# A change to a kernel

A Trainium2 kernel in raw Bass. Each change is traced through the code before it is run; then its result is given, and at the end why.

## The inputs

From the reference program:

~~~python
D_MODEL = 1024
BATCH = 1
SEQ = 1024
DEPTH = 1
GRID_W = 64
CTX_LEN = 256
H_A = 8
KV_A = 2
G_A = H_A // KV_A
DH_A = 64
WINDOW = 128
BLOCK = 128
BAND = BLOCK + 2 * WINDOW
H_B = 8
NOPE_B = 64
ROPE_B = 32
V_B = 64
Q_RANK = 384
KV_RANK = 256
MLA_SCALE = (NOPE_B + ROPE_B) ** -0.5
W_QA = H_A * DH_A
W_KA = KV_A * DH_A
W_VA = KV_A * DH_A
IN_WIDTHS = (W_QA, W_KA, W_VA, Q_RANK, KV_RANK, ROPE_B)
IN_DIM = sum(IN_WIDTHS)
SPLIT_POINTS = tuple(int(v) for v in np.cumsum(IN_WIDTHS)[:-1])
MIX_DIM = H_A * DH_A + H_B * V_B
N_EXPERTS = 16
CAP_FACTOR = 2
D_FF = 512
ROPE_BASE = 10000.0
EPS = 1e-6
CHUNK = 64
GDN_HEADS = 4
GDN_DK = 128
GDN_DV = 128
GDN_CONV = 4
ATT_HEADS = 8
ATT_DH = 64
ATT_BAND = 9
REL_CLIP = 128
D_FF_2 = 2816
FFN_CONV = 3
KEY_A = GDN_HEADS * GDN_DK
VAL_A = GDN_HEADS * GDN_DV
WIDTH_B = ATT_HEADS * ATT_DH
IN_SIZES = (KEY_A, KEY_A, VAL_A, VAL_A, GDN_HEADS, GDN_HEADS,
            WIDTH_B, WIDTH_B, WIDTH_B, D_MODEL, D_MODEL)
D_IN = sum(IN_SIZES)
def setup_inputs(seed=0):
    out = dict(first_inputs(seed))
    for name, value in second_inputs(seed + 1).items():
        if name != "x":
            out[name + "_2"] = value
    return out
def setup_inputs(seed=0):
    import zlib
    import numpy as np
    out = dict(_drawn_inputs(seed))
    spreads = {}
    factors = {'ctx': 2.696,
     'b_mod': 6.66,
     'norm_attn': 8.0,
     'norm_ffn': 6.896,
     'sink': 8.0,
     'q_norm': 8.0,
     'kv_norm': 8.0,
     'w_q_up': 2.856,
     'norm_mix_w_2': 4.714,
     'gdn_norm_w_2': 7.558,
     'norm_ffn_w_2': 13.36,
     'conv_ffn_b_2': 14.256,
     'norm_final_w_2': 7.48,
     'rel_bias_2': 3.419}
    for name, (base, spread) in spreads.items():
        noise = np.random.default_rng([zlib.crc32(name.encode()), seed]).standard_normal(out[name].shape)
        drawn = base * np.exp(spread * noise) if base else spread * noise
        out[name] = __import__('jax').numpy.asarray(drawn.astype(out[name].dtype))
    for name, factor in factors.items():
        out[name] = (out[name] * factor).astype(out[name].dtype)
    return out
~~~

## The kernel

This version passes the check below. Parts that the changes do not touch are left out, as marked.

~~~python
import numpy as np
import concourse.bass as bass
from concourse import mybir
F32 = mybir.dt.float32
BF16 = mybir.dt.bfloat16
U32 = mybir.dt.uint32
I32 = mybir.dt.int32
ALU = mybir.AluOpType
ACT = mybir.ActivationFunctionType
AX = mybir.AxisListType
P = 128
D = 1024
KD = D // P
SEQ, CTX = 1024, 256
NT, NC = SEQ // P, CTX // P
NK = NT + NC
BANK = 512
# ... lines 18 to 24 left out
W_Q, W_K, W_V, W_CKV, W_KR, W_CQ = 0, 512, 640, 768, 1024, 1056
W_IN = 1440
NE, CAP, FF = 16, 128, 512
KF = FF // P
GH, GDK = 4, 128
CHUNK = 64
# ... lines 31 to 34 left out
class Chain:
    def __init__(self, eng, sem):
        self.eng, self.sem, self.n = eng, sem, 0
    def put(self, ins):
        ins.then_inc(self.sem, 1)
        self.n += 1
# ... lines 41 to 45 left out
class Core:
    def __init__(self, nc):
        self.nc = nc
        self.ps = nc.alloc_psum_tensor("banks", [P, 8 * BANK], F32)
# ... lines 50 to 52 left out
    def sem(self, name):
        self.mine.append(self.nc.alloc_semaphore(name))
        return self.mine[-1]
# ... lines 56 to 61 left out
    def area(self, name, at, *shape, dtype=F32, parts=P):
        n = int(np.prod(shape)) * (2 if dtype == BF16 else 4) // 4
        assert at + n <= self.words, (name, at, n, self.words)
        return self.nc.alloc_sbuf_tensor_at(name, [parts, *shape], dtype, offset=self.base + 4 * at)
    def bank(self, b, n=BANK):
        return self.ps[:, BANK * b:BANK * b + n]
def transpose_groups(c, name, groups, ident):
    nc = c.nc
    tp, by_act, by_dve = (c.sem(f"{name}_{x}") for x in ("transposed", "out_act", "out_dve"))
# ... lines 71 to 104 left out
        last = nc.tensor.matmul(out[32 * (q % 4):32 * (q % 4) + 32, :], silu[:, q, :], w[:, q, :], start=q < 4, stop=q >= 4, skip_group_check=True)
    return last
def first_rows(c, k, d, x, later_x, ring, part):
    nc = c.nc
    cond_in, early_in, wm_in = c.sem("cond_in"), c.sem("constants_in"), [c.sem(f"wmod_in{i}") for i in range(4)]
    cleared, silu, sums, copied, columns, link, scales = (c.sem(f"mod_{s}") for s in ("cleared", "silu", "sums", "copied", "columns", "link", "scales"))
    squared, rooted, inverted, normed, turned, by_act, by_dve = (
        c.sem(f"rows_{s}") for s in ("squared", "rooted", "inverted", "normed", "turned", "by_act", "by_dve"))
    with nc.Block(no_gpsimd_drain=True) as block:
# ... lines 114 to 149 left out
        def _(pe):
# ... lines 151 to 155 left out
            for m in range(16):
                pe.wait_ge(copied, m // 4 + 1)
                last = nc.tensor.matmul(c.bank(4)[:, 2 * m:2 * m + 2], part[:, m // 4, P * (m % 4):P * (m % 4) + P], k.pick[:, :], start=True, stop=True,
                                        skip_group_check=True)
# ... lines 160 to 191 left out
def project_in(c, k, d, x, junk, slab, parts, ones):
    nc = c.nc
    wm_in, summed, picked, mod_done, ones_made, slab_link = (c.sem(f"side_mod_{s}") for s in ("w_in", "summed", "picked", "done", "ones", "link"))
    FIRST, LAST_SLAB = 4, 10
    mm, vec, copied, sq, scaled, sd, rs, link, turn = (c.sem(f"in_{s}") for s in
                                                       ("product", "rotated", "copied", "squares", "scaled", "root", "recip", "banks", "link"))
    squared, rooted, inverted, normed, turned, by_act, by_dve = (
        c.sem(f"late_rows_{s}") for s in ("squared", "rooted", "inverted", "normed", "turned", "by_act", "by_dve"))
# ... lines 200 to 213 left out
    with nc.Block(no_gpsimd_drain=True) as block:
# ... lines 215 to 228 left out
        def _(pe):
# ... lines 230 to 238 left out
            def side_pick(s):
# ... lines 240 to 247 left out
                if s < 8:
                    for j in range(4):
                        last = nc.tensor.matmul(c.bank(7)[:, 2 * j:2 * j + 2], part[:, P * j:P * j + P], ones[:, 0:2], start=True, stop=True,
                                                skip_group_check=True)
# ... lines 252 to 254 left out
            for t in range(NK):
# ... lines 256 to 260 left out
                cuts = [(0, 0, 512), (1, 512, 1024), (2, 1024, W_IN)] if t < NT else [(1, 512, 1024), (2, 1024, W_CQ)]
# ... lines 262 to 277 left out
        def _(dve):
# ... lines 279 to 322 left out
            def turned_out(slot):
                i = 2 * slot + 1
                dve.wait_ge(turned, i + 1)
                scale, shift = factors(i)
                nc.vector.tensor_scalar(target(i), bank_of(i), scale, shift, ALU.mult, ALU.add).then_inc(by_dve, 1)
            normed_rows(4, NT)
            for t in range(NK):
# ... lines 330 to 336 left out
                kr = k.kr_key[:, (t + NC) % NK, :]
# ... lines 338 to 340 left out
                if t < NT:
                    rotate(k.qk_tok[:, t, 0:512], c.ps[:, (t % 2) * SET:(t % 2) * SET + 512], k.tmp[:, 0:512], k.rope_a[:, t], 8, 16).then_inc(vec, 1)
                    dve.wait_ge(copied, t + 1)
                    rotate(k.qk_tok[:, t, 512:640], raw[:, 0:128], k.tmp[:, 512:640], k.rope_a[:, t], 2, 16).then_inc(vec, 1)
                    rotate(kr, raw[:, 512:544], k.tmp[:, 640:672], k.rope_b[:, t], 1, 8).then_inc(vec, 1)
                else:
                    dve.wait_ge(copied, t + 1)
                    nc.vector.tensor_copy(k.qk_tok[:, t, 512:640], raw[:, 0:128]).then_inc(vec, 1)
                    nc.vector.tensor_copy(kr, raw[:, 512:544]).then_inc(vec, 2)
# ... lines 350 to 356 left out
        def _(act):
# ... lines 358 to 365 left out
            def turned_out(slot):
                i = 2 * slot
                act.wait_ge(turned, i + 1)
                scale, shift = factors(i)
                nc.scalar.activation(target(i), bank_of(i), ACT.Identity, scale=scale, bias=shift).then_inc(by_act, 1)
            squares(4, NT)
            n_sq = 0
            for t in range(NK):
# ... lines 374 to 383 left out
                nc.scalar.activation(raw[:, 0:512], c.ps[:, base + 512:base + 1024], ACT.Identity).then_inc(link, 1)
                width = 416 if t < NT else 32
                nc.scalar.activation(raw[:, 512:512 + width], c.ps[:, base + 1024:base + 1024 + width], ACT.Identity).then_inc(copied, 1)
# ... lines 387 to 403 left out
def project_latent(c, k, kr4, q_rope):
    nc = c.nc
    made, rotated, spread, act_out, dve_out, link = (c.sem(f"up_{s}") for s in ("made", "rotated", "spread", "out_act", "out_dve", "link"))
# ... lines 407 to 411 left out
    first = NT // 2
    def bank(n):
        return c.bank(n % 8)
# ... lines 415 to 423 left out
    with nc.Block(no_gpsimd_drain=True) as block:
        @block.gpsimd
        def _(pool):
            nc.gpsimd.tensor_copy(kr4[:, :, :, :], k.kr_key[:, :, :].unsqueeze(2).to_broadcast([P, NK, 4, ROPE])).then_inc(spread, 1)
# ... lines 428 to 477 left out
        def _(dve):
            step = Chain(dve, link)
            def rotate(n, t):
# ... lines 481 to 489 left out
                for s in range(2):
                    step.put(nc.vector.tensor_tensor(o4[:, :, :, s, :], s4[:, :, :, 1 - s, :],
# ... lines 492 to 495 left out
            for n in range(first):
# ... lines 497 to 500 left out
            for n in range(first + 1, len(uses), 2):
# ... lines 502 to 512 left out
        self.tiles = len(values[0])
def attend_pairs(c, k, name, pairs, bufs, bias_in=None, before=None):
    nc = c.nc
    scored, apart, negmax, exped, sunk, inverted, evened, turned, out_act, out_dve, mixed, taken, link = (
        c.sem(f"{name}_{s}") for s in ("scored", "apart", "negmax", "exped", "sunk", "inverted", "evened", "turned", "out_act", "out_dve",
                                       "mixed", "taken", "link"))
    prob, probT, col, pre = bufs
    n = len(pairs)
    TURN, MIX = 5, 7
    pieces, of_pair, by = [], [], [0, 0]
    for s, pair in enumerate(pairs):
        mine = []
        for i, a in enumerate(range(0, 2 * pair.tiles, 4)):
# ... lines 526 to 534 left out
    def scores(u, e, a, m):
        at = begin(u) + e * pitch(u) + a
        return c.ps[:, at:at + m]
    def both(u):
        return c.ps[:, begin(u):begin(u) + 2 * pitch(u)].rearrange("p (e m) -> p e m", e=2)[:, :, 0:P * pairs[u].tiles]
# ... lines 540 to 543 left out
    def turn_bank(g, m):
        at = BANK * (TURN + pieces[g][5])
        return c.ps[:, at:at + m]
# ... lines 547 to 549 left out
    with nc.Block(no_gpsimd_drain=True) as block:
# ... lines 551 to 553 left out
        def _(pe):
            held = [0, 0]
            def turn(s):
                for g in of_pair[s]:
                    _, a, m, e, count, i = pieces[g]
                    pe.wait_ge(evened, 2 * s + 1 + (a + m - 1) // pairs[s].tiles)
                    if i < 2:
                        if held[i]:
                            pe.wait_ge(out_act, held[i])
# ... lines 563 to 567 left out
            for s in range(-2, n + 1):
                u = s + 2
                if u < n:
                    pair = pairs[u]
                    if u >= 2:
                        pe.wait_ge(exped if pre is None else negmax, 2 * (u - 1) if pre is None else u - 1)
                    shared_by = [e for e, a, _ in pair.keys if pair.tiles > 4 and (begin(u) + e * pitch(u) + a) // BANK in (1, 3)]
                    begun, i = set(), 0
                    for e, a, key in pair.keys:
                        m = key.shape[-1]
                        bank = (begin(u) + e * pitch(u) + a) // BANK
                        if pair.tiles > 4 and bank == 2 and u and bank not in begun:
                            pe.wait_ge(exped if pre is None else negmax, 2 * u - 1 if pre is None else u)
                        both_heads = pair.tiles > 4 and bank in (1, 3)
                        if both_heads and i and shared_by[i - 1] != e:
                            pe.wait_ge(apart, n_apart)
                        last = nc.tensor.matmul(scores(u, e, a, m), pair.q[e], key, start=bank not in begun, stop=True,
                                                skip_group_check=True)
                        begun.add(bank)
                        if both_heads:
                            i += 1
                            if i < len(shared_by) and shared_by[i] != e:
                                last.then_inc(apart, 1)
                                n_apart += 1
                    for e, a, mask in pair.masks:
                        last = nc.tensor.matmul(scores(u, e, a, P), k.ident_bf[:, :], mask, start=False, stop=True,
                                                skip_group_check=True)
                    last.then_inc(scored, 1)
                if s >= 1:
                    v = s - 1
                    for e, done in ((0, out_act), (1, out_dve)):
# ... lines 599 to 601 left out
                    if v:
                        pe.wait_ge(taken, v)
                    tiles = pairs[v].tiles
                    for j in range(tiles):
                        for e in range(2):
                            last = nc.tensor.matmul(product(v)[64 * e:64 * e + 64, :], pairs[v].values[e][j],
                                             probT[:, v % 2, P * (e * tiles + j):P * (e * tiles + j) + P],
                                             start=j == 0, stop=j == tiles - 1, skip_group_check=True)
                    last.then_inc(mixed, 1)
                if 0 <= s < n:
                    turn(s)
        def piece_out(eng, s, e, copy, done, which=(0, 1, 2)):
            for g in of_pair[s]:
                _, a, m, by_engine, _, i = pieces[g]
                if by_engine == e and i in which:
                    eng.wait_ge(turned, g + 1)
                    if s >= 2:
                        eng.wait_ge(mixed, s - 1)
                    copy(probT[:, s % 2, P * a:P * (a + m)], turn_bank(g, P * m)).then_inc(done, 1)
        @block.vector
        def _(dve):
            step = Chain(dve, link)
            def inverse(v):
                st = col[:, v % 4]
                dve.wait_ge(exped, 2 * (v + 1))
                if pairs[v].sink is not None:
                    dve.wait_ge(sunk, v + 1)
                    step(nc.vector.tensor_tensor(st[:, 2, :], st[:, 2, :], st[:, 4, :], ALU.add))
                nc.vector.reciprocal(st[:, 0, :], st[:, 2, :]).then_inc(inverted, 1)
            for s in range(-2, n + 1):
                u = s + 2
                if u < n:
                    pair, st = pairs[u], col[:, u % 4]
                    dve.wait_ge(scored, u + 1)
                    if u >= 4:
                        dve.wait_ge(evened, 2 * (u - 3))
                    if pre is None:
                        step(nc.vector.reduce_max(st[:, 0, :], both(u), AX.X, negate=True))
                        step(nc.vector.scalar_tensor_tensor(st[:, 1, :], pair.sink, -1.0, st[:, 0, :], ALU.mult, ALU.min))
                        nc.vector.tensor_tensor(st[:, 3, :], pair.sink, st[:, 1, :], ALU.add).then_inc(negmax, 1)
                    else:
                        if u == 0:
                            dve.wait_ge(bias_in, 16)
                        if u >= 2:
                            dve.wait_ge(exped, 2 * (u - 1))
                        m = P * pair.tiles
                        for e in range(2):
                            step.put(nc.vector.tensor_tensor_reduce(out=pre[:, u % 2, e, 0:m], in0=scores(u, e, 0, m), in1=pair.bias[e],
                                                                    scale=1.0, scalar=NEG, op0=ALU.add, op1=ALU.max,
                                                                    accum_out=st[:, 0, e:e + 1]))
                        step.wait()
                        nc.vector.tensor_scalar(st[:, 1, :], st[:, 0, :], -1.0, None, ALU.mult).then_inc(negmax, 1)
# ... lines 654 to 657 left out
                if s >= 1:
                    v = s - 1
                    dve.wait_ge(mixed, v + 1)
                    if s < n and len(of_pair[s]) == 3:
                        dve.wait_ge(turned, of_pair[s][2] + 1)
                    nc.vector.tensor_copy(pairs[v].out, product(v)).then_inc(taken, 1)
                if 0 <= s < n:
                    piece_out(dve, s, 1, nc.vector.tensor_copy, out_dve)
        @block.gpsimd
        def _(pool):
            for s, pair in enumerate(pairs):
                m = P * pair.tiles
                pool.wait_ge(inverted, s + 1)
                for e in range(2):
                    nc.gpsimd.tensor_tensor(prob[:, s % 3, e, 0:m], prob[:, s % 3, e, 0:m], col[:, s % 4, 0, e:e + 1].to_broadcast([P, m]),
                                            ALU.mult).then_inc(evened, 1)
        @block.scalar
        def _(act):
            def copied(s, i):
                piece_out(act, s, 0, lambda to, src: nc.scalar.activation(to, src, ACT.Identity), out_act, (i,))
            def exponents(u, e):
                m, st = P * pairs[u].tiles, col[:, u % 4]
                nc.scalar.activation(prob[:, u % 3, e, 0:m], scores(u, e, 0, m) if pre is None else pre[:, u % 2, e, 0:m],
                                     ACT.Exp, bias=st[:, 1, e:e + 1], accum_out=st[:, 2, e:e + 1]).then_inc(exped, 1)
            for s in range(-2, n):
# ... lines 683 to 685 left out
                if u < n:
                    pair, st = pairs[u], col[:, u % 4]
                    act.wait_ge(negmax, u + 1)
                    if pair.sink is not None:
                        nc.scalar.activation(st[:, 4, :], st[:, 3, :], ACT.Exp).then_inc(sunk, 1)
                    if u >= 3:
                        act.wait_ge(turned, of_pair[u - 3][-1] + 1)
                    exponents(u, order(u)[0])
                if s >= 0:
                    copied(s, 1)
                if u < n:
# ... lines 697 to 715 stand in the diff
        @block.sync
        def _(sp):
            sp.dma_start(k.w_out[0], d["w_out"][0]).then_inc(k.w_out_in[0], 16)
            sp.wait_ge(mixed, n // 2)
            sp.dma_start(k.w_out[1], d["w_out"][1]).then_inc(k.w_out_in[1], 16)
        @block.gpsimd
        def _(pool):
            pool.wait_ge(mixed, 4)
            for half in range(2):
                pool.wait_ge(k.w_out_in[half], 16)
                row = k.gate_a[:, BANK * half:BANK * half + BANK].unsqueeze(1).to_broadcast([P, 2, BANK])
                for q in range(0, KD, 2):
                    w = k.w_out[half][:, q:q + 2, :]
                    nc.gpsimd.tensor_tensor(w, w, row, ALU.mult).then_inc(k.w_out_gated, 1)
        @block.tensor
        def _(pe):
            def score(p):
                if p:
                    pe.wait_ge(exped, 2 * p)
                qn, qr = heads[p].q
                kn, kr = heads[p].keys
# ... lines 737 to 773 stand in the diff
                        last = nc.tensor.matmul(product()[64 * e:64 * e + 64, :], heads[p].values[e][j],
                                                probT[:, p % 2, P * (NK * e + j):P * (NK * e + j) + P], start=j == 0, stop=j == NK - 1,
                                                skip_group_check=True)
                last.then_inc(mixed, 1)
            score(0)
            for p in range(n):
                if p + 1 < n:
                    score(p + 1)
                turn(p, 0)
                turn(p, 1)
                if p:
                    mix(p - 1)
                turn(p, 2)
                turn(p, 3)
                turn(p, 4)
            mix(n - 1)
        @block.vector
# ... lines 791 to 799 stand in the diff
                step(nc.vector.reciprocal(st[:, 2, :], st[:, 1, :]))
# ... lines 801 to 806 stand in the diff
                nc.vector.tensor_copy(heads[p].out, product()).then_inc(taken, 1)
            maxima(0)
            even(0, 0)
            even(0, 1)
# ... lines 811 to 824 stand in the diff
            def exponents(p):
                if p >= 2:
                    act.wait_ge(turned, PIECES * (p - 1))
                for e in range(2):
                    act.wait_ge(negmax, 2 * p + e + 1)
                    nc.scalar.activation(prob[:, p % 2, e, :], scores(e), ACT.Exp, bias=col[:, p % 4, 0, e:e + 1],
                                         accum_out=col[:, p % 4, 1, e:e + 1]).then_inc(exped, 1)
            def turned_out(p, i):
                act.wait_ge(turned, PIECES * p + i + 1)
                if i == 0 and p >= 2:
                    act.wait_ge(mixed, p - 1)
                nc.scalar.activation(place(p, i), turn_bank(i), ACT.Identity).then_inc(out_act, 1)
# ... lines 837 to 845 stand in the diff
    g = lambda t: list(range(t, t + 4))
    F = k.F
    x_all, later_x = c.area("x_all", F, 4, D), c.area("x_later", F + 36096, 6, D)
    k.hT = c.area("hT", F + 10240, KD, SEQ)
    k.hcT = c.area("hcT", F + 18432, KD, CTX)
    k.w_in = [c.area(f"w_in{i}", F + 20480 + 4096 * i, KD, n) for i, n in enumerate((512, 512, W_IN - 1024))]
    k.junk = k.tmp
    k.w_in_in = [c.sem(f"w_in_in{i}") for i in range(3)]
    k.w_out_in = [c.kept_sem(f"w_out_in{i}") for i in range(2)]
    k.late_in = c.sem("late_constants_in")
    k.tile_in = [c.kept_sem(f"tile_in{t}") for t in range(NK)]
    k.up_in = {"q": c.sem("w_q_up_in"), "kv": c.sem("w_kv_up_in")}
    first_rows(c, k, d, x_all, later_x, c.area("wmod_ring", F + 32000, 3, KD, BANK), c.area("mod_parts", F + 44288, 4, BANK))
    k.qk_tok = c.area("qk_tok", F, NK, 640)
    k.lat_tok = c.area("lat_tok", F + 33024, NK, 640)
    k.kr_key = c.area("kr_key", F + 6400, NK, ROPE)
    k.v_a = c.area("v_a", F + 6720, NK, 128)
    k.raw = c.area("raw", F + 8000, 2, 928)
    k.lstat = c.area("lstat", F + 9856, 3, NK, 2)
# ... lines 865 to 867 left out
    k.kT_a = c.area("kT_a", F + 14336, NK * P)
    k.cqT = c.area("cqT", F + 20480, KQ, SEQ)
    k.ckvT = c.area("ckvT", F + 23552, KKV, NK * P)
# ... lines 871 to 888 left out
    bufs = (c.area("prob", F + 30464, 3, 2, 5 * P), c.area("probT", F + 34304, 2, 10 * P), c.area("softmax_columns", F + 36864, 4, 5, 2), None)
# ... lines 890 to 910 left out
                if hi > qt:
                    masks.append((e, CTX + P * (hi - lo), k.mask_next[:, :]))
            tiles = [0, 1] + [NC + t for t in range(lo, hi + 1)]
            pairs.append(Pair([k.qT_a[64 * e:64 * e + 64, j, P * qt:P * qt + P] for e in range(2)], keys,
                              [[k.v_a[:, t, 64 * e:64 * e + 64] for t in tiles] for e in range(2)],
                              k.OT[:, j, P * qt:P * qt + P], masks,
                              k.sink[:, :].rearrange("p (e j) -> p j e", e=2)[:, j, :]))
    attend_pairs(c, k, "window", pairs, bufs, before=up_weights)
    qT_and_w = c.area("qT_b_and_w_out", F + 30464, HB, SEQ)
# ... lines 920 to 926 stand in the diff
    k.w_out = [c.area("w_out0", F + 1024, KD, BANK)[:, :, :],
               qT_and_w[:, 0:HB // 2, :].rearrange("p h n -> p (h n)").rearrange("p (q n) -> p q n", n=BANK)]
    k.w_out_gated = c.kept_sem("w_out_gated")
    attend_latent(c, k, "latent", heads, bufs, d)
def mix_and_route(c, k, d):
    nc = c.nc
    product, first_out, combined, w_summed, rows_summed, squared, rooted, inverted, normed, turned, h_by_act, h_by_dve, logits = (
        c.sem(f"mix_{s}") for s in ("product", "first_out", "combined", "w_summed", "rows_summed", "squared", "rooted", "inverted", "normed",
                                    "turned", "h_by_act", "h_by_dve", "logits"))
    shifted, exped, soft, lists, ranked, listed, link = (
        c.sem(f"route_{s}") for s in ("shifted", "exped", "soft", "lists", "ranked", "listed", "link"))
# ... lines 938 to 947 left out
    B11, B12, B21, B22 = (k.w_out[half][:, 4 * low:4 * low + 4, :] for low in range(2) for half in range(2))
# ... lines 949 to 965 left out
    with nc.Block(no_gpsimd_drain=True) as block:
# ... lines 967 to 1016 left out
        def _(pe):
            def mix(p, m):
# ... lines 1019 to 1029 left out
                for q in range(4):
                    last = nc.tensor.matmul(c.bank(BANK_OF[m]), x[:, q, :], w[:, q, :], start=q == 0 and m != 2, stop=q == 3,
                                            skip_group_check=True)
                last.then_inc(product, 1)
            def turn(t):
# ... lines 1035 to 1038 left out
                for q in range(KD):
                    last = nc.tensor.transpose(c.ps[:, 4 * BANK + P * q:4 * BANK + P * q + P], xn[:, t % 4, P * q:P * q + P], k.ident[:, :])
                last.then_inc(turned, 1)
            def rate(t):
# ... lines 1043 to 1048 left out
                for q in range(KD):
                    last = nc.tensor.matmul(rated_rows(t)[32 * (q % 4):32 * (q % 4) + 32, :], k.w_router[:, q, :], h2T[:, t % 2, q, :],
                                            start=q < 4, stop=q >= 4, skip_group_check=True)
                last.then_inc(rated, 1)
            def pick(t):
                pe.wait_ge(rows_out, t + 1)
                nc.tensor.matmul(c.bank(6 + t // 4)[:, NE * (t % 4):NE * (t % 4) + NE], k.rated[:, t % 2, :], k.pick16[:, :], start=True, stop=True,
                                 skip_group_check=True).then_inc(logits, 1)
# ... lines 1057 to 1086 left out
            for j in range(4):
                last = nc.tensor.transpose(c.ps[0:32 + NE, 6 * BANK + P * j:6 * BANK + P * j + P], aff[:, j, :], k.ident[:, :])
# ... lines 1089 to 1099 left out
            for i, (at, src) in enumerate(((0, vals), (0, idxf), (32, rev[0]), (32, rev[1]))):
# ... lines 1101 to 1103 left out
        def _(act):
            def turned_out(t):
                act.wait_ge(turned, t + 1)
                if t >= 2:
                    act.wait_ge(rated, t - 1)
                for q in range(4):
                    last = nc.scalar.activation(h2T[:, t % 2, q, :], c.ps[:, 4 * BANK + P * q:4 * BANK + P * q + P], ACT.Identity,
                                                scale=k.scale_f[:, q:q + 1], bias=k.mod[:, 16 + q, 0:1])
                last.then_inc(h_by_act, 1)
            def exponents(b):
                act.wait_ge(shifted, b + 1)
                a = aff[:, :, 32 * b:32 * b + NE]
                nc.scalar.activation(a, a, ACT.Exp).then_inc(exped, 1)
# ... lines 1117 to 1154 left out
        def _(dve):
# ... lines 1156 to 1159 left out
            def turned_out(t):
                dve.wait_ge(turned, t + 1)
                if t >= 2:
                    dve.wait_ge(rated, t - 1)
                for q in range(4, 8):
                    last = nc.vector.tensor_scalar(h2T[:, t % 2, q, :], c.ps[:, 4 * BANK + P * q:4 * BANK + P * q + P], k.scale_f[:, q:q + 1],
                                                   k.mod[:, 16 + q, 0:1], ALU.mult, ALU.add)
                last.then_inc(h_by_dve, 1)
# ... lines 1168 to 1175 left out
            def soften(b, part):
# ... lines 1177 to 1185 left out
                else:
                    dve.wait_ge(exped, b + 1)
# ... lines 1188 to 1395 left out
def join_blocks(c, k, d, loads, x, xw, junk, stat, hT, w_z, w_ba, ring, ring_in, ba_rows, z, w_v, T, T3):
    nc = c.nc
    squared, weighed, weighed_sq, rooted, inverted, scaled, passed, rooted2, inverted2, normed, turned, by_act, by_dve = (
        c.sem(f"join_{s}") for s in ("squared", "weighed", "weighed_squared", "rooted", "inverted", "scaled", "passed", "rooted2", "inverted2",
                                     "normed", "turned", "by_act", "by_dve"))
# ... lines 1401 to 1405 left out
    with nc.Block(no_gpsimd_drain=True) as block:
# ... lines 1407 to 1430 left out
        def _(act):
# ... lines 1432 to 1439 left out
            def turned_out(t):
                act.wait_ge(turned, t + 1)
                for q in range(4):
                    last = nc.scalar.activation(hT[:, q, P * t:P * t + P], turned_at(t, q), ACT.Identity, scale=k.norm_mix[:, q:q + 1])
                last.then_inc(by_act, 1)
# ... lines 1445 to 1462 left out
            for t in range(NT):
                act.wait_ge(product, t + 1)
                nc.scalar.activation(z[:, t], c.bank(t % 4).rearrange("p (h n) -> p h n", h=GH), ACT.Silu).then_inc(copied, 1)
                if t == 5:
                    act.wait_ge(ba_made, 1)
                    nc.scalar.activation(ba_rows[:, :, :], c.ps[:, 4 * BANK:6 * BANK].rearrange("p (b n) -> p b n", b=2), ACT.Identity).then_inc(ba_out, 1)
# ... lines 1469 to 1472 left out
        def _(dve):
            def first(t):
# ... lines 1475 to 1491 left out
            def turned_out(t):
                dve.wait_ge(turned, t + 1)
                if t == 0:
                    dve.wait_ge(mix_in, 16)
                for q in range(4, KD):
                    last = nc.vector.tensor_scalar(hT[:, q, P * t:P * t + P], turned_at(t, q), k.norm_mix[:, q:q + 1], None, ALU.mult)
                last.then_inc(by_dve, 1)
# ... lines 1499 to 1569 left out
    nc, F = c.nc, k.F
# ... lines 1571 to 1573 left out
    at = F + 23552
# ... lines 1575 to 1610 left out
class Filler:
# ... lines 1612 to 1619 left out
        at = max(self.points.values(), default=0)
# ... lines 1621 to 1623 left out
    def multiply(self, pe, key):
        nc = self.c.nc
        while self.n < self.points[key]:
            f, half, q = self.n // 16, self.n // 8 % 2, self.n % 8
# ... lines 1628 to 1638 left out
    def copy_out(self, act, key):
        nc = self.c.nc
        while 8 * (self.out + 1) <= self.points[key]:
            u = self.out
            f, half = u // 2, u % 2
# ... lines 1644 to 1650 left out
            nc.scalar.activation(to, self.c.bank(6 + half), ACT.Identity, scale=self.k.qb_scale[:, f:f + 1]).then_inc(self.copied, 1)
# ... lines 1652 to 1659 left out
def delta_features(c, k, d, hT, w, w_in, qv, kT, v_tile, acc, u, sq, T, T3, S, part, rows, w_v):
# ... lines 1661 to 1679 left out
        flat, at = qv[:, :, :, :, :].rearrange("p h t r n -> p (h t r n)"), 2 * P * (NT * h + t0) - CHUNK
        last = 2 * P * (NT * h + NT - 1) + CHUNK
# ... lines 1682 to 1694 left out
        at = (2 * f + g) * K + K - 1 - j
        return k.conv_taps[:, at:at + 1]
    with nc.Block(no_gpsimd_drain=True) as block:
# ... lines 1698 to 1727 left out
        def _(pe):
            for f in range(N):
                pe.wait_ge(w_in[f % 2], 16 * (f // 2 + 1))
                for m in ORDER:
# ... lines 1732 to 1742 left out
                    for q in range(4):
                        last = nc.tensor.matmul(product(f, m), wt[:, q, :], x[:, q, :], start=q == 0 and m != 2, stop=q == 3,
                                                skip_group_check=True)
# ... lines 1746 to 1826 left out
def delta_tokens(c, k, d, hT, w_v, v, qv, kT, v_tile, kd, kbg, vb, rows, fill):
    nc = c.nc
    rows_link = c.sem("first_rows_link")
    linear, exped, logged, gated, sums, exponents, scaled = (c.sem(f"gates_{s}") for s in ("linear", "exp", "log", "gate", "sums", "exponents",
                                                                                          "scaled"))
    copied, turned, used, stored, link = (c.sem(f"tokens_{s}") for s in ("copied", "turned", "used", "stored", "link"))
    product = k.v_made
    G = k.gates
    T = NT * GH
    by_token = lambda x: x.rearrange("p (t h) -> p t h", h=GH)
    col = lambda r, t: G[:, r, GH * t:GH * t + GH].unsqueeze(2).to_broadcast([P, GH, P])
    hd = lambda x: x.rearrange("p (h n) -> p h n", h=GH)
    flat = qv[:, :, :, :, :].rearrange("p h t r n -> p (h t r n)")
    with nc.Block(no_gpsimd_drain=True) as block:
# ... lines 1841 to 1882 left out
        def _(act):
# ... lines 1884 to 1888 left out
            nc.scalar.activation(G[:, G_LOG:G_LOG + 2, :], G[:, G_MIN:G_MIN + 2, :], ACT.Exp).then_inc(exped, 1)
            act.wait_ge(exped, 1)
# ... lines 1891 to 1906 left out
        def _(dve):
# ... lines 1908 to 1932 left out
            for t in range(NT):
                dve.wait_ge(turned, t + 1)
                for to, b, r in ((kd, 2, G_KD), (kbg, 2, G_KBG), (vb, 3, G_BETA)):
                    nc.vector.tensor_tensor(to[:, t], hd(c.bank(b + 2 * (t % 2))), col(r, t), ALU.mult).then_inc(used, 1)
def decay_rows(nc, k, step, gtri, gK, gQ, t):
# ... lines 1938 to 1940 left out
    col = lambda r: g[:, r, GH * t:GH * t + GH].unsqueeze(2).to_broadcast([P, GH, CHUNK])
# ... lines 1942 to 1946 left out
def delta_inverse(c, k, qv, kT, kbg, vb, PT, w, fill, gates_turned):
    nc = c.nc
    spread, made, exps, exps_q, paired, at, placed, masked, one, base, t1, t1_out, z, sub, fin, uv_out, wt_out, link = (
        c.sem(f"inv_{s}") for s in ("spread", "made", "decay", "decay_q", "paired", "rows", "placed", "masked", "first", "base", "t1", "t1_out",
                                    "z", "sub", "final", "uv_out", "wt_out", "link"))
    gtri, gK, gQ, EK, EQ, LT, Lm, U, X, T = w
    LV, RING, C = 6, 4, CHUNK
    W = GH * C
    def bank(t, b, n=W):
        return c.bank(3 * (t % 2) + b, n)
# ... lines 1957 to 2117 left out
def delta_scan(c, k, qv, kd, PT, UV, S, Sg, Us, o, tq, z, fill, gates_turned):
    nc = c.nc
    wq, us, ku, st, sg, ot, link = (c.sem(f"scan_{s}") for s in ("wq", "u", "ku", "state", "decayed", "out", "link"))
    N = SEQ // CHUNK
    fill.plan([(("scan", n), 1) for n in range(N)])
    with nc.Block(no_gpsimd_drain=True) as block:
# ... lines 2124 to 2131 left out
        def _(pe):
            for n in range(N):
                t, r = n // 2, n % 2
                rows, turned = slice(CHUNK * r, CHUNK * r + CHUNK), slice(CHUNK - CHUNK * r, 2 * CHUNK - CHUNK * r)
                pe.wait_ge(st, n + 1)
# ... lines 2137 to 2149 left out
                last.then_inc(link, 1)
# ... lines 2151 to 2154 left out
        def _(pool):
            for n in range(N):
                t, r = n // 2, n % 2
                pool.wait_ge(st, n + 1)
# ... lines 2159 to 2164 left out
        def _(dve):
            hd = lambda x: x.rearrange("p (h n) -> p h n", h=GH)
            nc.vector.memset(S[:, :], 0.0).then_inc(st, 1)
            dve.wait_ge(gates_turned, 32)
            for n in range(N):
# ... lines 2170 to 2177 left out
                nc.vector.tensor_tensor(S[:, :], Sg[:, :], c.bank(2), ALU.add).then_inc(st, 1)
                dve.wait_ge(link, n + 1)
                dve.wait_ge(ot, 2 * n + 1)
                nc.vector.tensor_tensor(o[turned, t], hd(tq[turned, :]), hd(c.ps[turned, 3 * BANK:4 * BANK]), ALU.add).then_inc(ot, 1)
def gated_norm(c, k, o, z, tmp, cols, oaT, loads, fill):
    nc = c.nc
    sums, rooted, link, made, turned, out = (c.sem(f"gnorm_{s}") for s in ("sums", "root", "link", "made", "turned", "out"))
    T = NT * GH
# ... lines 2186 to 2233 left out
def mix_branches(c, k, d, hT, aT, bT, big, small, S, T, Ta, Tb, part, pr, sig, w_o, x, slot, xn, norm_row, stat, junk, hT3, ffn_w, ffn_S, WT, copies):
    nc = c.nc
    G, N = 8, 16
    s_in = [c.sem(f"branch_s_in{i}") for i in range(2)]
    made, rows_summed, w_summed, first_out, corner_out, combined, opened, scaled, mixed = (
        c.sem(f"branch_{s}") for s in ("product", "rows_summed", "w_summed", "first_out", "corner_out", "combined", "opened", "scaled", "mixed"))
    w_o_in, row_in = [c.sem(f"w_out_2_in{i}") for i in range(2)], c.sem("norm_row_in")
    w_o_summed, t_summed, made_o, copied_o, added = (c.sem(f"out_{s}") for s in ("w_summed", "t_summed", "product", "copied", "added"))
    squared, rooted, inverted, normed, turned, by_act, by_dve = (
        c.sem(f"x3_{s}") for s in ("squared", "rooted", "inverted", "normed", "turned", "by_act", "by_dve"))
# ... lines 2244 to 2301 left out
    with nc.Block(no_gpsimd_drain=True) as block:
        @block.sync
        def _(sp):
# ... lines 2305 to 2331 left out
            sp.wait_ge(mixed, 8)
# ... lines 2333 to 2378 left out
        def _(pe):
# ... lines 2380 to 2387 left out
            for g in range(N):
                arrived(pe, g)
                for m in ORDER:
# ... lines 2391 to 2405 left out
                    for q in range(kt(g)):
                        last = nc.tensor.matmul(product(g, m), wt[:, q, :], b[:, q, :], start=q == 0 and m != 2, stop=q == kt(g) - 1,
                                                skip_group_check=True)
                    last.then_inc(made, 1)
            for i, m in O_ORDER:
                if m == 1:
                    if i == 0:
                        pe.wait_ge(combined, 6 * (N - 1) + 1)
                        pe.wait_ge(mixed, 4)
# ... lines 2415 to 2453 left out
        def _(act):
            def turned_out(n):
                t = TILES[n]
                act.wait_ge(turned, n + 1)
                nc.scalar.activation(hT3[:, 0:4, P * t:P * t + P], c.bank(4).rearrange("p (q n) -> p q n", q=4), ACT.Identity).then_inc(by_act, 1)
# ... lines 2459 to 2493 left out
        def _(dve):
# ... lines 2495 to 2526 left out
            def turned_out(n):
                t = TILES[n]
                dve.wait_ge(turned, n + 1)
                nc.vector.tensor_copy(hT3[:, 4:8, P * t:P * t + P], c.bank(5).rearrange("p (q n) -> p q n", q=4)).then_inc(by_dve, 1)
# ... lines 2531 to 2612 left out
def ffn_up(c, k, d, hT, raw, L1, L2, X2, act, acc, u, corners, T, part, chain, down):
# ... lines 2614 to 2658 left out
    def split_out(m, n):
        b, half = {1: (0, 0), 6: (0, 0), 7: (0, 0), 2: (1, 0), 5: (1, 1), 3: (2, 0), 4: (2, 1)}[n]
# ... lines 2661 to 2668 left out
    with nc.Block(no_gpsimd_drain=True) as block:
# ... lines 2670 to 2704 left out
        def _(pool):
# ... lines 2706 to 2714 left out
            def sums_of_split(p, ms, at):
                g = ms[0] in (7, 4)
                half = slice(0, 2) if len(ms) == 2 else slice(ms[0] in (3, 4), 1 + (ms[0] in (3, 4)))
# ... lines 2718 to 2754 left out
        def _(pe):
# ... lines 2756 to 2773 left out
            def split(p, m):
# ... lines 2775 to 2781 left out
                for n in (1, 2, 5, 6, 3, 4, 7):
# ... lines 2783 to 2787 left out
                    for q in range(2):
                        last = nc.tensor.matmul(split_out(m, n), wt[:, q, :], x[:, q, :], start=q == 0 and n not in (6, 7), stop=q == 1,
                                                skip_group_check=True)
# ... lines 2791 to 2975 left out
        left, _, right, _, _ = PRODUCTS[s // N]
# ... lines 2977 to 3127 left out
def second_block(c, k, d, out):
    nc = c.nc
    at = [k.F2]
    def put(name, *shape, dtype=F32):
        n = int(np.prod(shape)) * (2 if dtype == BF16 else 4) // 4
        t = c.area("s_" + name, at[0], *shape, dtype=dtype)
        at[0] += -(-n // 8) * 8
        return t
# ... lines 3136 to 3140 left out
    k.tri, k.same, k.first_half, k.second_half = (loaded(n, P) for n in ("tri", "same", "first_half", "second_half"))
# ... lines 3142 to 3151 left out
    A = at[0]
# ... lines 3153 to 3159 left out
    M = A + 8192
# ... lines 3161 to 3183 left out
    rows = (c.area("inv_gtri", M + 34816, H), c.area("inv_gK", M + 35072, 2, H), c.area("inv_gQ", M + 35584, 2, H))
    delta_tokens(c, k, d, hT, w_v, c.area("v_rows", M + 24576, NT, BANK), qv, kT, v_tile, kd, kbg, vb, rows, fill)
    PT = c.area("PT", M + 24576, NT, GH, CHUNK)
    B, W = M + 8192, M + 28672
# ... lines 3188 to 3207 left out
    bufs = (c.area("band_prob", M + 8192, 3, 2, 5 * P), c.area("band_probT", M + 21504, 2, 10 * P), c.area("band_cols", M + 24064, 4, 5, 2),
            c.area("band_pre", M + 24448, 2, 2, 5 * P))
# ... lines 3210 to 3247 left out
    X, R = A + 6144, M + 18432
# ... lines 3249 to 3251 left out
    U = R + 12288
# ... lines 3253 to 3298 left out
    same = i // CHUNK == o // CHUNK
# ... lines 3300 to 3309 left out
    at = [0]
    def put(name, *shape, dtype=F32, parts=P):
        n = int(np.prod(shape)) * (2 if dtype == BF16 else 4) // 4
        t = c.area(name, at[0], *shape, dtype=dtype, parts=parts)
        at[0] += -(-n // 8) * 8
        return t
# ... lines 3316 to 3339 left out
    k.F = at[0]
# ... lines 3341 to 3424 left out
~~~

## The check

Each version is built for the chip and then run in the instruction-level simulator with its race detector on. The run must end, and the outputs must be finite and agree with the reference within bounds. A version can fail by a data race, a semaphore race, a deadlock, NaN or inf, wrong values, a read of memory that it has not written, or a refusal by the build. The simulator fills memory that was never written with NaN and refuses most reads of bytes that still belong to an earlier tile. The race detector takes semaphore waits and drains, with what follows from them, as order. Queue order serves between TensorE's matmuls and transposes, except in the row-tile case below; on another engine it does not order a compute instruction's write after an earlier compute instruction's read, whatever the distance. It also counts as data races, when nothing orders them, two engines on one PSUM bank and 32-partition quadrant, reads included; two matmuls from different row tiles of one tiling mode into one bank and quadrant; and two Pool instructions in which different Q7 cores both read or both write the same 16 partitions, the cores being counted from each operand's start partition. A wait on an engine's compute instruction covers its earlier compute instructions. Most reads of SBUF or PSUM bytes last written under another tensor's name are refused, padding included.

## Change 1, to the kernel above

~~~diff
--- before.py
+++ after.py
@@ -697,19 +697,18 @@
                     exponents(u, order(u)[1])
 def attend_latent(c, k, name, heads, bufs, d):
     nc = c.nc
-    scored, negmax, exped, evened, turned, out_act, out_dve, mixed, taken, link = (
-        c.sem(f"{name}_{s}") for s in ("scored", "negmax", "exped", "evened", "turned", "out_act", "out_dve", "mixed", "taken", "link"))
+    apart, ends_scored, scored, negmax, exped, evened, turned, out_act, out_dve, mixed, taken, link = (
+        c.sem(f"{name}_{s}") for s in ("apart", "ends_scored", "scored", "negmax", "exped", "evened", "turned", "out_act", "out_dve", "mixed", "taken", "link"))
     prob, probT, col = bufs
     n, W, CUT = len(heads), NK * P, BANK // 2
-    TURN = 6
     PIECES = 5
-    ON_ACT, ON_DVE = {0: 1, 1: 2, 4: 3}, {2: 1, 3: 2}
+    ON_ACT, ON_DVE = {0: 1, 2: 2, 4: 3}, {1: 1, 3: 2}
     def scores(e, a=0, m=W):
-        return c.ps[:, 3 * BANK * e + a:3 * BANK * e + a + m]
+        return c.ps[:, W * e + a:W * e + a + m]
     def turn_bank(i):
-        return c.bank(TURN + (0, 1, 1, 0, 1)[i])
+        return c.bank((5, 6, 5, 7, 6)[i])
     def product():
-        return c.bank(TURN, P)
+        return c.bank(7, P)
     def place(p, i):
         return probT[:, p % 2, BANK * i:BANK * i + BANK]
     with nc.Block(no_gpsimd_drain=True) as block:
@@ -737,37 +736,46 @@
                 for a in range(0, W, CUT):
                     for e in range(2):
                         half = slice(64 * e, 64 * e + 64)
-                        nc.tensor.matmul(scores(e, a, CUT), qn[half, :], kn[half, a:a + CUT], start=a % BANK == 0, stop=False, skip_group_check=True)
-                for round_ in ((0, 512), (256, 768), (1024,)):
-                    for e in range(2):
-                        for i, a in enumerate(round_):
-                            rows = slice(64 * e + 32 * i, 64 * e + 32 * i + 32)
-                            last = nc.tensor.matmul(scores(e, a, CUT), qr[rows, :], kr[rows, a:a + CUT], start=False, stop=True, skip_group_check=True)
+                        first = a in ((0, 512), (0, 256, 768))[e]
+                        if e == 0 and a == 4 * CUT:
+                            pe.wait_ge(apart, 2 * p + 1)
+                        last = nc.tensor.matmul(scores(e, a, CUT), qn[half, :], kn[half, a:a + CUT], start=first, stop=False, skip_group_check=True)
+                        if e == 1 and a == 0:
+                            last.then_inc(apart, 1)
+                for round_, cuts in enumerate((((0, 0, 1024), (0, 1, 512), (1, 0, 256), (1, 1, 768)),
+                                               ((0, 0, 0), (0, 1, 768), (1, 1, 1024), (1, 0, 0)), ((0, 0, 256), (1, 0, 512)))):
+                    for e, i, a in cuts:
+                        rows = slice(64 * e + 32 * i, 64 * e + 32 * i + 32)
+                        if round_ == 1 and e == 1 and a == 0:
+                            pe.wait_ge(apart, 2 * p + 2)
+                        last = nc.tensor.matmul(scores(e, a, CUT), qr[rows, :], kr[rows, a:a + CUT], start=False, stop=True, skip_group_check=True)
+                        if round_ == 0 and e == 0 and a == 4 * CUT:
+                            last.then_inc(apart, 1)
+                    if round_ == 1:
+                        last.then_inc(ends_scored, 1)
                 last.then_inc(scored, 1)
             def turn(p, i):
                 if i == 0:
                     pe.wait_ge(evened, 2 * p + 1)
                     if p:
-                        pe.wait_ge(out_dve, 2 * (p - 1) + ON_DVE[3])
+                        pe.wait_ge(out_act, 3 * (p - 1) + ON_ACT[2])
                 elif i == 1:
                     if p:
                         pe.wait_ge(out_act, 3 * (p - 1) + ON_ACT[4])
                 elif i == 2:
                     pe.wait_ge(evened, 2 * p + 2)
-                    pe.wait_ge(out_act, 3 * p + ON_ACT[1])
+                    pe.wait_ge(out_act, 3 * p + ON_ACT[0])
                 elif i == 3:
                     if p:
                         pe.wait_ge(taken, p)
-                    else:
-                        pe.wait_ge(out_act, 3 * p + ON_ACT[0])
                 else:
-                    pe.wait_ge(out_dve, 2 * p + ON_DVE[2])
+                    pe.wait_ge(out_dve, 2 * p + ON_DVE[1])
                 for j in range(4):
                     e, t = divmod(4 * i + j, NK)
                     last = nc.tensor.transpose(turn_bank(i)[:, P * j:P * j + P], prob[:, p % 2, e, P * t:P * t + P], k.ident[:, :])
                 last.then_inc(turned, 1)
             def mix(p):
-                pe.wait_ge(out_act, 3 * p + (ON_ACT[4] if p == n - 1 else 3 + ON_ACT[0]))
+                pe.wait_ge(out_act, 3 * p + ON_ACT[4])
                 pe.wait_ge(out_dve, 2 * p + ON_DVE[3])
                 for j in range(NK):
                     for e in range(2):
@@ -791,9 +799,13 @@
         def _(dve):
             step = Chain(dve, link)
             def maxima(p):
+                dve.wait_ge(ends_scored, p + 1)
+                st = col[:, p % 4]
+                step.put(nc.vector.reduce_max(st[:, 3, :], c.bank(2).rearrange("p (e n) -> p e n", e=2), AX.X))
                 dve.wait_ge(scored, p + 1)
                 for e in range(2):
-                    nc.vector.reduce_max(col[:, p % 4, 0, e:e + 1], scores(e), AX.X, negate=True).then_inc(negmax, 1)
+                    step(nc.vector.reduce_max(st[:, 4, e:e + 1], scores(e, CUT * e, W - CUT), AX.X))
+                    nc.vector.tensor_scalar(st[:, 0, e:e + 1], st[:, 4, e:e + 1], st[:, 3, e:e + 1], -1.0, ALU.max, ALU.mult).then_inc(negmax, 1)
             def even(p, e):
                 dve.wait_ge(exped, 2 * p + e + 1)
                 st = col[:, p % 4, :, e:e + 1]
@@ -801,6 +813,8 @@
                 nc.vector.tensor_scalar(prob[:, p % 2, e, :], prob[:, p % 2, e, :], st[:, 2, :], None, ALU.mult).then_inc(evened, 1)
             def turned_out(p, i):
                 dve.wait_ge(turned, PIECES * p + i + 1)
+                if i == 1 and p >= 2:
+                    dve.wait_ge(mixed, p - 1)
                 nc.vector.tensor_copy(place(p, i), turn_bank(i)).then_inc(out_dve, 1)
             def take(p):
                 dve.wait_ge(mixed, p + 1)
@@ -811,14 +825,13 @@
             for p in range(n):
                 if p + 1 < n:
                     maxima(p + 1)
+                turned_out(p, 1)
                 if p:
                     take(p - 1)
-                turned_out(p, 2)
                 if p + 1 < n:
                     even(p + 1, 0)
+                    even(p + 1, 1)
                 turned_out(p, 3)
-                if p + 1 < n:
-                    even(p + 1, 1)
             take(n - 1)
         @block.scalar
         def _(act):
@@ -837,9 +850,9 @@
             exponents(0)
             for p in range(n):
                 turned_out(p, 0)
-                turned_out(p, 1)
                 if p + 1 < n:
                     exponents(p + 1)
+                turned_out(p, 2)
                 turned_out(p, 4)
 def first_attention(c, k, d, upto=99):
     nc = c.nc
@@ -920,7 +933,7 @@
     k.qT_b, k.kT_b, k.kr_b = qT_and_w, c.area("kT_b", F + 10496, HB // 2, NK * P), c.area("kr_b", F + 15616, NK * P)
     k.v_b = c.area("v_b", F + 5376, NK, 512)
     project_latent(c, k, c.area("key_rope", F + 4096, NK, 4, ROPE), c.area("query_rope", F, NT, HB, 2, ROPE))
-    bufs = (c.area("prob_b", F + 16896, 2, 2, NK * P), c.area("probT_b", F + 22016, 2, 2 * NK * P), c.area("softmax_columns_b", F, 4, 3, 2))
+    bufs = (c.area("prob_b", F + 16896, 2, 2, NK * P), c.area("probT_b", F + 22016, 2, 2 * NK * P), c.area("softmax_columns_b", F, 4, 5, 2))
     heads = [Pair([k.qT_b[:, 2 * i + r, P * qt:P * qt + P] for r in range(2)], [k.kT_b[:, i, :], k.kr_b[:, :]],
                   [[k.v_b[:, t, 64 * (2 * i + e):64 * (2 * i + e) + 64] for t in range(NK)] for e in range(2)],
                   k.OT[:, 4 + i, P * qt:P * qt + P]) for i in range(HB // 2) for qt in range(NT)]
~~~

### Trace

1. The diff, hunk by hunk.
- Semaphores `apart` and `ends_scored` are added and `TURN` goes. `ON_ACT`/`ON_DVE` exchange pieces 1 and 2. `scores` is packed at `W * e`, turn banks become 5, 6, 5, 7, 6, and `product()` is bank 7.
- `score`: new start flags, new rope rounds, two waits on `apart`. `turn` and `mix`: new waits.
- `maxima`: a reduction of bank 2, then two partial reductions and a combine, in columns 3 and 4.
- DVE `turned_out`: a wait on `mixed` for piece 1.
- DVE and ACT loops reordered.
- `softmax_columns_b` grows from `4, 3, 2` to `4, 5, 2`.

2. Layout. W = 10·128 = 1280, CUT = 256. Head 0 covers columns 0..1279: banks 0, 1 and the low half of 2. Head 1 covers 1280..2559: the high half of bank 2, then 3 and 4. No matmul output of 256 columns crosses a bank. Head 1 cuts 0, 256, 512, 768, 1024 fall in banks 2, 3, 3, 4, 4. Turn banks 5, 6 and 7 are disjoint from the scores.

3. Start flags. `first = a in ((0, 512), (0, 256, 768))[e]` opens banks 0, 1 for head 0 and 2, 3, 4 for head 1. Could bank 2 lose a half? Head 1's a=0 clears the bank's bits and writes the high half. Head 0's a=1024 has start False. The Trainium skill's PSUM page says such a matmul overwrites where the bit is clear, so the low half is fresh. The reverse order would add to stale data, but `pe.wait_ge(apart, 2 * p + 1)` stands before it, and the increment is on e=1, a=0, issued four cuts earlier. At p=0 that is value 1; at p=31, value 63, after 62 from earlier trips. The order holds.

4. Row tiles, rope part. The 32-row tiles start at 64e+32i.
- Round 0: tile 0 → bank 2, tile 32 → bank 1, tile 64 → bank 3, tile 96 → bank 4.
- Round 1: tile 0 → bank 0, tile 32 → bank 1, tile 96 → bank 4, tile 64 → bank 2.
- Round 2: tile 0 → bank 0, tile 64 → bank 3.

Only bank 2 meets two tiles. Its second, `(1, 0, 0)`, follows `pe.wait_ge(apart, 2 * p + 2)`, which round 0's a=1024 raises. That wait also covers head 0's 64-row matmul into bank 2. In banks 0, 1, 3 and 4 each head's 64-row tile is followed by a 32-row tile inside the same rows, so neither is a pair from two row tiles of one mode. Each head gets every cut exactly once: 1024, 512, 0, 768, 256 and 256, 768, 1024, 0, 512. Either i is usable if `qr` and `kr` hold copies in each 32 rows; `kr4` is made with 4 copies and `query_rope` with 2 per head, which fits.

5. DVE reading bank 2 early. `ends_scored` is on round 1's last matmul, which is `(1, 0, 0)`, the last write to bank 2. Round 2 touches banks 0 and 3 only. Does ACT still read bank 2 from trip p-1? `score(p)` waits `exped` at 2p, so both old exponents are finished. No collision there.

6. DVE against ACT afterwards. `exponents(p)` for e=0 reads banks 0, 1, 2 after `negmax` 2p+1. DVE then still reduces head 1: `scores(1, 256, 1024)` is columns 1536..2559, banks 3 and 4. Head 0's part is `scores(0, 0, 1024)`, banks 0 and 1, finished before that `negmax`. ACT's e=1 waits for 2p+2, past all DVE reads. The banks are separate at each moment.

7. Values and chain in `maxima`. Bank 2 viewed as `p e n` with n=256 reduces to [128, 2]: head 0's last cut and head 1's first, into column 3. The partial maximum goes to column 4, and `tensor_scalar` gives max(col4, col3)·(-1), the negated maximum over 1280. Is column 3 visible on the same engine? It is a `step.put`, then `step(...)` follows. The body of `Chain.__call__` is left out; `step(reciprocal)` followed by a use of `st[:, 2, :]` in the passing code shows it as put and wait. A wait on the later instruction covers the earlier one. The operands are fp32 SBUF columns, a pointer scalar and an immediate: legal on the vector engine. Reuse of `col[p % 4]` comes four trips later, after `negmax` → `exped` → `even`'s wait on DVE, so the old reads are ordered.

8. Columns area. 40 words at F instead of 24. `query_rope` at F covers 4096 words and ends with `project_latent`; `w_out0` begins at F+1024. Columns 3 and 4 are written by DVE under the new name before the combine reads them. No overlap appears.

9. Turn waits, counts. ACT copies 0, 2, 4 in order (3p+1, 3p+2, 3p+3); DVE copies 1, 3 (2p+1, 2p+2).
- Turn 0, bank 5: last user piece 2 of p-1, `out_act` 3(p-1)+2. Matches.
- Turn 1, bank 6: piece 4 of p-1, 3(p-1)+3. Matches.
- Turn 2, bank 5: piece 0, 3p+1, plus `evened` 2p+2 since tiles 10 and 11 belong to head 1.
- Turn 3, bank 7: product of p-1, `taken` p; at p=0 nothing in this block used the bank.
- Turn 4, bank 6: piece 1, `out_dve` 2p+1.
- `mix(p)` into bank 7: piece 3 copied at `out_dve` 2p+2, pieces 0, 2, 4 by 3p+3. All five places of `probT` are written.

The dropped wait on piece 0 of p+1 belonged to the shared bank that no longer exists.

10. Write after read in `probT`. Place (p, 1) replaces what `mix(p-2)` read; DVE waits `mixed` p-1 for p≥2, and piece 3 follows it. ACT's piece 0 has its own wait, ahead of 2 and 4. At p=2 the value is 1, from `mix(0)`, issued in trip 1. Ordered.

11. Deadlock, trip 0. DVE does `maxima(0)`, evens both, then `maxima(1)`: PE's `score(1)` needs `exped` 2, which ACT's `exponents(0)` gives. PE turns 0 and 1; ACT copies 0 and runs `exponents(1)` on `negmax` 3 and 4. DVE copies 1, evens trip 1. PE's turn 2 needs `out_act` 1, turn 3 nothing, turn 4 `out_dve` 1; then DVE copies 3, ACT copies 2 and 4.

Middle trip p: `mix(p-1)` needs 3p and 2p, both from the finished trip p-1; DVE's `take(p-1)` waits `mixed` p and precedes `turned_out(p, 3)`, whose turn needs `taken` p. `even(p+1, ·)` needs exponents that depend on `maxima(p+1)` and turned 5p+1, earlier on all queues.

Last trip 31: `mix(31)` needs 96 and 64, both produced, then `take(31)`. No cycle.

12. Weighing. No fault found. Semaphore release and the unseen helper bodies are in left-out lines; two more semaphores are a small growth. The riskiest new access is head 0's a=1024 matmul sharing bank 2 with head 1, closed by `pe.wait_ge(apart, 2 * p + 1)` and, for rope, `pe.wait_ge(apart, 2 * p + 2)`; DVE's early read is closed by `dve.wait_ge(ends_scored, p + 1)`. The forecast is that the version passes.

Verdict before the run: it passes the check (chance of passing: 88 in 100).

### Result

The version passed the check. It also gave the right result on a Trainium2 chip.

## Why change 1 passed

A near version failed with a data race:

~~~text
PsumBankConflict: PSUM bank conflict (core 0): PE WRITE(banks) and the earlier PE WRITE(banks) both use PSUM bank 2, partitions 0-31, and nothing orders them: the earlier instruction is PE instruction #1476 and engine PE is only synchronized with PE instructions through #1474. PSUM collision: two Tensor Engine matmuls from different row tiles (stationary operands at SBUF partitions 64 and 0, tiling mode 64x128) write the same PSUM bank quadrant (partitions 0-127 and 0-127) without ordering. The PE array runs different row tiles of one tiling mode concurrently; on trn2 this is NRT error 1004 (PSUM_COLLISION) at 4 or more fp32 columns per matmul and silently wrong sums at 1-2 columns.
[cut]
~~~

From that version to this one:

~~~diff
--- before.py
+++ after.py
@@ -698,6 +698,6 @@
 def attend_latent(c, k, name, heads, bufs, d):
     nc = c.nc
-    ends_scored, scored, negmax, exped, evened, turned, out_act, out_dve, mixed, taken, link = (
-        c.sem(f"{name}_{s}") for s in ("ends_scored", "scored", "negmax", "exped", "evened", "turned", "out_act", "out_dve", "mixed", "taken", "link"))
+    apart, ends_scored, scored, negmax, exped, evened, turned, out_act, out_dve, mixed, taken, link = (
+        c.sem(f"{name}_{s}") for s in ("apart", "ends_scored", "scored", "negmax", "exped", "evened", "turned", "out_act", "out_dve", "mixed", "taken", "link"))
     prob, probT, col = bufs
     n, W, CUT = len(heads), NK * P, BANK // 2
@@ -738,10 +738,18 @@
                         half = slice(64 * e, 64 * e + 64)
                         first = a in ((0, 512), (0, 256, 768))[e]
-                        nc.tensor.matmul(scores(e, a, CUT), qn[half, :], kn[half, a:a + CUT], start=first, stop=False, skip_group_check=True)
+                        if e == 0 and a == 4 * CUT:
+                            pe.wait_ge(apart, 2 * p + 1)
+                        last = nc.tensor.matmul(scores(e, a, CUT), qn[half, :], kn[half, a:a + CUT], start=first, stop=False, skip_group_check=True)
+                        if e == 1 and a == 0:
+                            last.then_inc(apart, 1)
                 for round_, cuts in enumerate((((0, 0, 1024), (0, 1, 512), (1, 0, 256), (1, 1, 768)),
-                                               ((0, 0, 0), (0, 1, 768), (1, 0, 0), (1, 1, 1024)), ((0, 0, 256), (1, 0, 512)))):
+                                               ((0, 0, 0), (0, 1, 768), (1, 1, 1024), (1, 0, 0)), ((0, 0, 256), (1, 0, 512)))):
                     for e, i, a in cuts:
                         rows = slice(64 * e + 32 * i, 64 * e + 32 * i + 32)
+                        if round_ == 1 and e == 1 and a == 0:
+                            pe.wait_ge(apart, 2 * p + 2)
                         last = nc.tensor.matmul(scores(e, a, CUT), qr[rows, :], kr[rows, a:a + CUT], start=False, stop=True, skip_group_check=True)
+                        if round_ == 0 and e == 0 and a == 4 * CUT:
+                            last.then_inc(apart, 1)
                     if round_ == 1:
                         last.then_inc(ends_scored, 1)
~~~

The change packs the scores at `W * e`, with W = 1280, so head 0's last cut and head 1's first cut share bank 2. The bank therefore gets matmuls from two row tiles: head 1's from SBUF rows 64 up, head 0's from rows 0 up.

The near version lacks `apart`. Its message names bank 2, stationary operands at partitions 64 and 0, and tiling mode 64x128. Only two 64-row matmuls write bank 2: (e=1, a=0), then (e=0, a=1024). That fixes the pair. Here the first raises `apart` and `pe.wait_ge(apart, 2 * p + 1)` holds the second.

The rope matmuls form a second such pair, from 32-row tiles at 0 and 64. `pe.wait_ge(apart, 2 * p + 2)` orders them, and moving `(1, 0, 0)` behind `(1, 1, 1024)` makes it last in its round, the matmul that raises `ends_scored`. The message as printed does not show this pair; that the near version would fail there too is likely, not run.

The deciding rule is in the message and on the PSUM page: different row tiles of one tiling mode may not write one bank and quadrant unordered, and queue order does not count. Before the change, heads started at `3 * BANK * e`, banks 0 and 3, so no bank was shared.

The trace in hindsight. Step 4 applies the deciding rule, but under "Row tiles, rope part". Step 3 asks of the 64-row pair only whether bank 2 "could lose a half", a matter of written bits; the collision that the near version reported is not stated for that pair. Step 12 does name the pair's shared bank and both closing waits.

The recounts agree: `apart` 63 at p=31, bank 2 from two tiles, 40 column words, `mix(p-1)` at 3p and 2p.

Step 4's copies in `qr` and `kr` and step 7's `Chain` call rest on left-out lines. The right values on the chip and in the check support both.

To carry over. When scores are repacked so that two heads on different row tiles share a PSUM bank, list every matmul into that bank by its stationary rows and tiling mode. Find a wait or an explicit drain between each pair of different row tiles of one mode that write the same quadrant; queue order and correct start flags do not order them.
